# Start-up loads of the length-masked softmax: four whole-slot prefetches instead of three plus one narrowed load, with the Pool loop's semaphore counts rebased

A Trainium2 kernel in Tile, reviewed for correctness before it was run.

## The reference

~~~python
import numpy as np
def setup_inputs():
    batch, heads, seq_q, seq_k = 16, 8, 256, 256
    return {
        "x": np.random.randn(batch, heads, seq_q, seq_k).astype(np.float32),
        "lengths": np.random.randint(seq_k // 2, seq_k, size=batch).astype(np.int32),
    }
def reference(x: np.ndarray, lengths: np.ndarray) -> np.ndarray:
    batch, heads, seq_q, seq_k = x.shape
    result = np.zeros_like(x)
    for b in range(batch):
        length = lengths[b]
        masked = x[b, :, :, :length].copy()
        masked = masked - np.max(masked, axis=-1, keepdims=True)
        exp_masked = np.exp(masked)
        result[b, :, :, :length] = exp_masked / np.sum(exp_masked, axis=-1, keepdims=True)
    return result.astype(np.float32)
import numpy as _np_drawn
_drawn = setup_inputs
def setup_inputs():
    _np_drawn.random.seed(256373062)
    return _drawn()
~~~

## The kernel before

This version passed the check below.

~~~python
from contextlib import ExitStack
import concourse.bass as bass
import concourse.tile as tile
from concourse import bass_utils, mybir
from concourse._compat import with_exitstack
F32 = mybir.dt.float32
BF16 = mybir.dt.bfloat16
I32 = mybir.dt.int32
ALU = mybir.AluOpType
AX = mybir.AxisListType.X
EXP = mybir.ActivationFunctionType.Exp
DVE = mybir.EngineType.DVE
ACT = mybir.EngineType.Activation
POOL = mybir.EngineType.Pool
@with_exitstack
def kernel_body(
    ctx: ExitStack,
    tc: tile.TileContext,
    x: bass.AP,
    lengths: bass.AP,
    out: bass.AP,
):
    nc = tc.nc
    P = nc.NUM_PARTITIONS
    batch, heads, seq_q, seq_k = x.shape
    rows = heads * seq_q
    assert rows % P == 0
    nt = rows // P
    half = nt // 2
    quarter = nt // 4
    x_f = x.rearrange("b h q k -> b (h q) k").rearrange("b (p t) k -> b p t k", p=P)
    out_f = out.rearrange("b h q k -> b (h q) k").rearrange("b (p t) k -> b p t k", p=P)
    slots = 8
    ahead = 3
    assert ahead == 3 and slots == 8 and batch == 16
    def batch_of(pos):
        return pos + 1 if pos < ahead else {ahead: 15, 15: 0}.get(pos, pos)
    widths = list(range(160, 248, 8))
    low = widths[0]
    mid = seq_k // 2
    big = 1.0e30
    def parts(b):
        if b == 0:
            cuts = [0, 2, quarter, half, nt]
        elif b < 8:
            cuts = [0, half, half + quarter, nt]
        elif b < 13 or b == batch - 1:
            cuts = [0, half, nt]
        else:
            cuts = [0, nt]
        return [slice(i, j) for i, j in zip(cuts, cuts[1:])]
    pool = ctx.enter_context(tc.tile_pool(name="all", bufs=1))
    psum = ctx.enter_context(tc.tile_pool(name="psum", bufs=1, space=bass.MemoryType.PSUM))
    xt = pool.tile([P, slots, nt, seq_k], F32, name="xt")
    word64 = pool.tile([1, batch], mybir.dt.int64, name="word64")
    word = word64.bitcast(I32)
    len_b = pool.tile([1, batch], BF16, name="len_b")
    ones = pool.tile([1, P], BF16, name="ones")
    len_f = psum.tile([P, batch], F32, name="len_f")
    len_s = pool.tile([P, batch], F32, name="len_s")
    iota_i = pool.tile([P, seq_k], I32, name="iota_i")
    down = pool.tile([P, seq_k], F32, name="down")
    row_sum = pool.tile([P, batch, nt], F32, name="row_sum")
    inv_sum = pool.tile([P, batch, nt], F32, name="inv_sum")
    warm = pool.tile([P, 1], F32, name="warm")
    seed = pool.tile([1, 2], F32, name="seed")
    sum_low, sum_high = 1.0e-15, 1.0e30
    ones_c = pool.tile([P, 1], BF16, name="ones_c")
    ends = pool.tile([P, 3], F32, name="ends")
    bad = pool.tile([P, 3], BF16, name="bad")
    count = psum.tile([1, 3], F32, name="count")
    redo = pool.tile([1, 1], F32, name="redo")
    redo_bits = redo.bitcast(I32)
    neg_max = pool.tile([P, nt], F32, name="neg_max")
    sum_g = pool.tile([P, nt], F32, name="sum_g")
    inv_g = pool.tile([P, nt], F32, name="inv_g")
    sem = lambda n: ctx.enter_context(nc.semaphore(n))
    s_st = [sem("s_st0"), sem("s_st1")]
    with tc.tile_critical(no_gpsimd_drain=True):
        s_word = sem("s_word")
        s_ones = sem("s_ones")
        s_lenb = sem("s_lenb")
        s_lenf = sem("s_lenf")
        s_ld = [sem(f"s_ld{k}") for k in range(ahead + 1)]
        s_sw = [sem("s_sw0"), sem("s_sw1")]
        s_iota = sem("s_iota")
        s_fill = sem("s_fill")
        s_v = sem("s_v")
        s_min = sem("s_min")
        s_exp = sem("s_exp")
        s_out = sem("s_out")
        s_bad = sem("s_bad")
        s_count = sem("s_count")
        s_redo = sem("s_redo")
        g_ld = sem("g_ld")
        g_v = sem("g_v")
        g_exp = sem("g_exp")
        g_out = sem("g_out")
        g_st = sem("g_st")
        def length(engine, at):
            return nc.values_load(
                at,
                engines=[engine],
                skip_runtime_bounds_check_because="compared with constants, never an address",
            )
        nc.scalar.dma_start(out=word64, in_=lengths[None, :]).then_inc(s_word, 16)
        for h in range(2):
            s = slice(h * half, (h + 1) * half)
            nc.sync.dma_start(out=xt[:, 0, s], in_=x_f[batch_of(0), :, s]).then_inc(s_ld[h], 16)
        for b in range(batch):
            s_b = s_st[b % 2]
            for s in parts(b):
                nc.sync.wait_ge(s_out, 2 * b + (s.stop - 1) // half + 1)
                if b == 0 and s.start == 2:
                    nc.sync.wait_ge(s_min, 3)
                if b >= 2 and s.start == 0:
                    nc.sync.wait_ge(s_b, 64 * (b // 2 + 1))
                nc.sync.dma_start(
                    out=out_f[batch_of(b), :, s, :], in_=xt[:, b % slots, s, :]
                ).then_inc(s_b, 16 * (1 if b == 0 else (s.stop - s.start) // quarter))
        nc.sync.wait_ge(s_st[0], 64 * (batch // 2 + 1))
        def pick(v, b, slot, par, ws):
            if len(ws) == 1:
                w = ws[0]
                nc.gpsimd.dma_start(
                    out=xt[:, slot, :, :w], in_=x_n[:, b, :, :w]
                ).then_inc(s_sw[par], 16)
                return
            m = (len(ws) - 1) // 2
            with nc.gpsimd.If(v <= ws[m]):
                pick(v, b, slot, par, ws[: m + 1])
            with nc.gpsimd.Else():
                pick(v, b, slot, par, ws[m + 1 :])
        x_n = x_f.rearrange("b p t c -> p b t c")
        x_g = x_f.rearrange("b p t c -> p b (t c)")
        o_g = out_f.rearrange("b p t c -> p b (t c)")
        nc.gpsimd.iota(
            iota_i, pattern=[[1, seq_k]], base=0, channel_multiplier=0
        ).then_inc(s_iota, 1)
        nc.gpsimd.memset(ones, 1.0).then_inc(s_ones, 1)
        nc.gpsimd.memset(ones_c, 1.0).then_inc(s_ones, 1)
        for par in range(2):
            nc.gpsimd.memset(seed[:, par : par + 1], 0.0).then_inc(s_st[par], 64)
        nc.gpsimd.wait_ge(s_v, 2)
        def fill(b):
            nc.gpsimd.memset(xt[:, b, :, low:], 0.0).then_inc(s_fill, 1)
        fill(ahead)
        for b in range(1, ahead):
            nc.gpsimd.dma_start(out=xt[:, b], in_=x_f[batch_of(b)]).then_inc(s_ld[b + 1], 16)
        nc.gpsimd.wait_ge(s_word, 16)
        nc.gpsimd.wait_ge(s_fill, 1)
        v_len = length(POOL, word[0:1, 30:31])
        pick(v_len, 15, ahead, 1, [160, 176, 192, 200, 208, 216, 224, seq_k])
        for b in range(ahead + 1, slots):
            fill(b)
        nc.gpsimd.wait_ge(s_fill, slots - ahead)
        with nc.Fori(0, batch // 2 - 2, 1, engines=[POOL]) as q:
            for par in range(2):
                n = 2 * q + (ahead + 1 + par)
                b = n % 15 if par == 1 else n
                v_len = length(POOL, word[0:1, bass.ds(2 * b, 1)])
                with nc.gpsimd.If(q >= 1):
                    nc.gpsimd.wait_ge(s_sw[par], 16 * q + 16 * par)
                    nc.gpsimd.wait_ge(s_st[par], 64 * q)
                if par:
                    with nc.gpsimd.Else():
                        nc.gpsimd.wait_ge(s_sw[par], 16)
                pick(v_len, bass.ds(b, 1), bass.ds(n % slots, 1), par, widths + [seq_k])
        nc.tensor.wait_ge(s_ones, 2)
        nc.tensor.wait_ge(s_lenb, 1)
        nc.tensor.matmul(len_f, lhsT=ones, rhs=len_b, start=True, stop=True).then_inc(s_lenf, 1)
        nc.tensor.wait_ge(s_bad, 3)
        nc.tensor.matmul(count, lhsT=ones_c, rhs=bad, start=True, stop=True).then_inc(s_count, 1)
        v = 0
        def step(ins):
            nonlocal v
            v += 1
            ins.then_inc(s_v, 1)
        nc.vector.wait_ge(s_iota, 1)
        step(
            nc.vector.tensor_scalar(
                out=down, in0=iota_i, scalar1=0.5, scalar2=-big, op0=ALU.add, op1=ALU.mult
            )
        )
        nc.vector.wait_ge(s_word, 16)
        nc.vector.tensor_copy(out=len_b, in_=word[:, ::2]).then_inc(s_lenb, 1)
        nc.vector.wait_ge(s_lenf, 1)
        step(
            nc.vector.tensor_scalar(
                out=len_s, in0=len_f, scalar1=big, scalar2=None, op0=ALU.mult
            )
        )
        nc.vector.wait_ge(s_v, v)
        def clip(b, s, lo, hi):
            t = xt[:, b % slots, s, lo:hi]
            return nc.vector.scalar_tensor_tensor(
                out=t,
                in0=down[:, None, lo:hi].to_broadcast([P, s.stop - s.start, hi - lo]),
                scalar=len_s[:, batch_of(b) : batch_of(b) + 1],
                in1=t,
                op0=ALU.add,
                op1=ALU.min,
            )
        def mask(b, s):
            if b == 0:
                nc.vector.wait_ge(s_ld[s.start // half], 16)
            elif b < ahead:
                nc.vector.wait_ge(s_ld[b + 1], 16)
            else:
                nc.vector.wait_ge(s_sw[b % 2], 16 * ((b - 1) // 2))
            clip(b, s, mid, seq_k).then_inc(s_min, 1)
        def divide(b, h):
            s = slice(h * half, (h + 1) * half)
            nc.vector.wait_ge(s_exp, 2 * b + h + 1)
            step(nc.vector.reciprocal(out=inv_sum[:, b, s], in_=row_sum[:, b, s]))
            nc.vector.wait_ge(s_v, v)
            t = xt[:, b % slots, s, :]
            nc.vector.tensor_tensor(
                out=t,
                in0=t,
                in1=inv_sum[:, b, s, None].to_broadcast([P, half, seq_k]),
                op=ALU.mult,
            ).then_inc(s_out, 1)
        mask(0, slice(0, half))
        mask(0, slice(half, nt))
        for b in range(batch):
            first = b != 1
            if first:
                divide(b, 0)
            if b + 1 < batch:
                mask(b + 1, slice(0, nt))
            if not first:
                divide(b, 0)
            divide(b, 1)
        sums = row_sum.rearrange("p b t -> p (b t)")
        checks = (
            (sums, ALU.max, sum_high, ALU.is_gt),
            (sums, ALU.min, sum_low, ALU.is_lt),
            (len_s, ALU.min, mid * big, ALU.is_lt),
        )
        for k, (values, op, _, _) in enumerate(checks):
            step(nc.vector.tensor_reduce(out=ends[:, k : k + 1], in_=values, op=op, axis=AX))
        nc.vector.wait_ge(s_v, v)
        for k, (_, _, edge, op) in enumerate(checks):
            nc.vector.tensor_scalar(
                out=bad[:, k : k + 1],
                in0=ends[:, k : k + 1],
                scalar1=edge,
                scalar2=None,
                op0=op,
            ).then_inc(s_bad, 1)
        nc.vector.wait_ge(s_count, 1)
        nc.vector.tensor_reduce(out=redo, in_=count, op=ALU.add, axis=AX).then_inc(s_redo, 1)
        g_t = xt[:, 0]
        nc.vector.wait_ge(s_redo, 1)
        v_redo = length(DVE, redo_bits[0:1, 0:1])
        with nc.vector.If(v_redo < 1):
            pass
        with nc.vector.Else():
            with nc.Fori(0, batch, 1, engines=[DVE]) as i:
                nc.vector.wait_ge(g_ld, 16 * i + 16)
                nc.vector.scalar_tensor_tensor(
                    out=g_t,
                    in0=down[:, None, :].to_broadcast([P, nt, seq_k]),
                    scalar=len_s[:, bass.ds(i, 1)],
                    in1=g_t,
                    op0=ALU.add,
                    op1=ALU.min,
                ).then_inc(g_v, 1)
                nc.vector.wait_ge(g_v, 3 * i + 1)
                nc.vector.tensor_reduce(
                    out=neg_max, in_=g_t, op=ALU.max, axis=AX, negate=True
                ).then_inc(g_v, 1)
                nc.vector.wait_ge(g_exp, nt * i + nt)
                nc.vector.reciprocal(out=inv_g, in_=sum_g).then_inc(g_v, 1)
                nc.vector.wait_ge(g_v, 3 * i + 3)
                nc.vector.tensor_tensor(
                    out=g_t,
                    in0=g_t,
                    in1=inv_g[:, :, None].to_broadcast([P, nt, seq_k]),
                    op=ALU.mult,
                ).then_inc(g_out, 1)
        nc.scalar.activation(out=warm, in_=nc.const_aps.tensor(0.0, (P, 1), F32), func=EXP)
        x_h = xt.rearrange("p s (h j) c -> p (s h) j c", h=2)
        sum_h = row_sum.rearrange("p b (h j) -> p (b h) j", h=2)
        def rows(at, i):
            for j in range(half):
                e = x_h[:, at, j, :]
                ins = nc.scalar.activation(out=e, in_=e, func=EXP, accum_out=sum_h[:, i, j])
            ins.then_inc(s_exp, 1)
        nc.scalar.wait_ge(s_min, 1)
        rows(slice(0, 1), slice(0, 1))
        with nc.Fori(1, 2 * batch, 1, engines=[ACT]) as i:
            nc.scalar.wait_ge(s_min, i // 2 + 2)
            rows(bass.ds(i % (2 * slots), 1), bass.ds(i, 1))
        nc.scalar.wait_ge(s_redo, 1)
        a_redo = length(ACT, redo_bits[0:1, 0:1])
        with nc.scalar.If(a_redo >= 1):
            for par in range(2):
                nc.scalar.wait_ge(s_st[par], 64 * (batch // 2 + 1))
            with nc.Fori(0, batch, 1, engines=[ACT]) as i:
                nc.scalar.dma_start(out=g_t, in_=x_g[:, bass.ds(i, 1)]).then_inc(g_ld, 16)
                nc.scalar.wait_ge(g_v, 3 * i + 2)
                with nc.Fori(0, nt, 1, engines=[ACT]) as t:
                    e = g_t[:, bass.ds(t, 1), :]
                    nc.scalar.activation(
                        out=e,
                        in_=e,
                        func=EXP,
                        bias=neg_max[:, bass.ds(t, 1)],
                        accum_out=sum_g[:, bass.ds(t, 1)],
                    ).then_inc(g_exp, 1)
                nc.scalar.wait_ge(g_out, i + 1)
                nc.scalar.dma_start(out=o_g[:, bass.ds(i, 1)], in_=g_t).then_inc(g_st, 16)
                nc.scalar.wait_ge(g_st, 16 * i + 16)
    with tc.tile_critical(no_gpsimd_drain=True):
        nc.sync.wait_ge(s_st[1], 64 * (batch // 2 + 1))
_INS = ['x', 'lengths']
_OUTS = [((16, 8, 256, 256), 'float32')]
def kernel(**inputs):
    import numpy as _np
    import concourse.bacc as _bacc
    import concourse.tile as _tile
    from concourse import mybir as _mybir
    from concourse.bass_utils import run_bass_kernel_spmd as _run
    nc = _bacc.Bacc("TRN2", target_bir_lowering=False, num_devices=1)
    arrays, args = {}, []
    for name in _INS:
        a = _np.ascontiguousarray(inputs[name])
        if a.dtype.kind in "iu":
            a = a.astype(_np.int64)
        arrays[f"in_{name}_dram"] = a
        args.append(nc.dram_tensor(f"in_{name}_dram", a.shape, _mybir.dt.from_np(a.dtype), kind="ExternalInput").ap())
    for i, (shape, dtype) in enumerate(_OUTS):
        dt = _mybir.dt.from_np(_np.dtype(dtype))
        args.append(nc.dram_tensor(f"out_{i}_dram", shape, dt, kind="ExternalOutput").ap())
    with _tile.TileContext(nc) as tc:
        kernel_body(tc, *args)
    r = _run(nc, [arrays], core_ids=[0])
    got = tuple(r.results[0][f"out_{i}_dram"] for i in range(len(_OUTS)))
    return got[0]
~~~

## The change

The kernel streams sixteen batches through eight SBUF slots, and most loads are narrowed to a width chosen at run time from the batch length. This change raises `ahead` from 3 to 4, so position 3 (batch 15) is now fetched whole, like positions 1 and 2, on its own semaphore. The one-off narrowed load, its length read and its private wait go away. Both `s_sw` semaphores then start their first load in the Pool loop, so their counts become the same for the two parities.

~~~diff
--- before.py
+++ after.py
@@ -30,12 +30,12 @@
     quarter = nt // 4
     x_f = x.rearrange("b h q k -> b (h q) k").rearrange("b (p t) k -> b p t k", p=P)
     out_f = out.rearrange("b h q k -> b (h q) k").rearrange("b (p t) k -> b p t k", p=P)
     slots = 8
-    ahead = 3
-    assert ahead == 3 and slots == 8 and batch == 16
+    ahead = 4
+    assert ahead == 4 and slots == 8 and batch == 16
     def batch_of(pos):
-        return pos + 1 if pos < ahead else {ahead: 15, 15: 0}.get(pos, pos)
+        return pos + 1 if pos < ahead - 1 else {ahead - 1: 15, 15: 0}.get(pos, pos)
     widths = list(range(160, 248, 8))
     low = widths[0]
     mid = seq_k // 2
     big = 1.0e30
@@ -147,25 +147,19 @@
         fill(ahead)
         for b in range(1, ahead):
             nc.gpsimd.dma_start(out=xt[:, b], in_=x_f[batch_of(b)]).then_inc(s_ld[b + 1], 16)
         nc.gpsimd.wait_ge(s_word, 16)
-        nc.gpsimd.wait_ge(s_fill, 1)
-        v_len = length(POOL, word[0:1, 30:31])
-        pick(v_len, 15, ahead, 1, [160, 176, 192, 200, 208, 216, 224, seq_k])
         for b in range(ahead + 1, slots):
             fill(b)
         nc.gpsimd.wait_ge(s_fill, slots - ahead)
         with nc.Fori(0, batch // 2 - 2, 1, engines=[POOL]) as q:
             for par in range(2):
-                n = 2 * q + (ahead + 1 + par)
+                n = 2 * q + (ahead + par)
                 b = n % 15 if par == 1 else n
                 v_len = length(POOL, word[0:1, bass.ds(2 * b, 1)])
                 with nc.gpsimd.If(q >= 1):
-                    nc.gpsimd.wait_ge(s_sw[par], 16 * q + 16 * par)
+                    nc.gpsimd.wait_ge(s_sw[par], 16 * q)
                     nc.gpsimd.wait_ge(s_st[par], 64 * q)
-                if par:
-                    with nc.gpsimd.Else():
-                        nc.gpsimd.wait_ge(s_sw[par], 16)
                 pick(v_len, bass.ds(b, 1), bass.ds(n % slots, 1), par, widths + [seq_k])
         nc.tensor.wait_ge(s_ones, 2)
         nc.tensor.wait_ge(s_lenb, 1)
         nc.tensor.matmul(len_f, lhsT=ones, rhs=len_b, start=True, stop=True).then_inc(s_lenf, 1)
@@ -206,9 +200,9 @@
                 nc.vector.wait_ge(s_ld[s.start // half], 16)
             elif b < ahead:
                 nc.vector.wait_ge(s_ld[b + 1], 16)
             else:
-                nc.vector.wait_ge(s_sw[b % 2], 16 * ((b - 1) // 2))
+                nc.vector.wait_ge(s_sw[b % 2], 16 * ((b - ahead) // 2 + 1))
             clip(b, s, mid, seq_k).then_inc(s_min, 1)
         def divide(b, h):
             s = slice(h * half, (h + 1) * half)
             nc.vector.wait_ge(s_exp, 2 * b + h + 1)
~~~

## The check

The check is the build for the chip, then a run in the instruction-level simulator with its race detector on. The run must end, and the outputs must be finite and agree with the reference within bounds. The ways it can end:

A. it passes
B. a data race: two accesses to the same memory (SBUF, PSUM or DRAM) that nothing orders, a PSUM bank conflict among them
C. a semaphore race: a wait that different increments can meet, or an increment or clear that is not ordered with a wait and can change what the wait sees
D. deadlock or hang: instructions wait on each other for ever, whether the build finds the cycle, the simulator stops, or the run times out
E. NaN or inf turns up in an output or on the way
F. wrong values: finite, but they differ from the reference by more than the check allows
G. a read of memory that was never written or still holds another tile's data, or an access out of bounds
H. the build refuses the kernel: no space, an operand or instruction that the hardware rules do not allow, or a check of the builder such as low-precision accumulation
I. the chip stops the program with an error

## The review, before the run

**Order of batches.** `batch_of` gives 1, 2, 3 for positions 0–2, 15 for position 3, 4–14 unchanged and 0 for position 15. This is the old mapping, since the new code tests `ahead - 1`. The loop has `n = 2 * q + (ahead + par)` with q = 0..5, so n runs 4..15. `n % 15` changes only 15 to 0, which agrees with `batch_of`. All sixteen batches are loaded and stored once.

**`s_ld`.** The list has `ahead + 1` = 5 entries. Position 0 uses indices 0 and 1. Positions 1–3 use `s_ld[b + 1]`, that is 2, 3 and 4. Each takes one DMA of 16, and `mask` waits for 16 on the same index. Position 3 now falls in the `elif b < ahead` branch, matching its new producer.

**`s_sw`, producer side.** Before trip q each parity has issued exactly q DMAs. The wait `16 * q` therefore means every earlier one has landed, and no two DMAs share a semaphore in flight. The removed `Else` wait covered the old position-3 load on `s_sw[1]`. At q = 0 nothing is outstanding there now.

**`s_sw`, consumer side.** The wait is `16 * ((b - ahead) // 2 + 1)`.
- b = 4 and 5 give 16.
- b = 6 and 7 give 32.
- b = 14 and 15 give 96, which equals six trips of 16.

No wait is short or beyond reach.

**Slot reuse.** Position n overwrites the slot of n − 8 after `wait_ge(s_st[par], 64 * q)`. For n = 11, q = 3 and the wait is 192: seed 64, position 1 with 64, position 3 with 64. The store of position 5 cannot add early, because sync waits for 192 before issuing it. For n = 8, q = 2 and the wait is 128: seed plus position 0, whose four parts add 16 each. For q = 1 the slots are fresh and the seed satisfies 64.

**Seed against the first store.** The first part of position 0 may add 16 before the seed lands. The other parts wait for `s_min` 3, which needs the load of position 1. Pool issues that load after the seed memsets. This is unchanged.

**Fills.** `fill(4)` and then fills 5, 6 and 7 give four increments, and `wait_ge(s_fill, slots - ahead)` asks for 4. Every narrowed DMA comes after that wait. The dropped `s_fill` wait of 1 ordered the slot-3 memset against its load, and slot 3 no longer has a memset.

**Uninitialised reads.** Slots 4–7 have columns 160–255 zeroed, and the narrowest load covers 0–159. When position 11 reuses slot 3 with a narrower load, the columns past its width hold finite softmax results of position 3. The clip from column 128 sends every column at or past the length to at most −0.5e30, and exp turns that into zero.

**Length word.** Pool still waits `s_word` 16 before any `values_load` in the loop.

**Deadlock.** Pool's first blocking wait, `s_v` 2, depends only on the iota, the ones memsets, the length DMA and the first matmul, all issued earlier. Vector reaches position 3 after three whole loads that wait on no slot. Past Pool's start-up waits on `s_v`, `s_word` and `s_fill`, loads 4–7 need only `s_sw` and the seed. Load 8 adds to these only the stores of position 0. There is no cycle.

**Build.** One more semaphore makes 27 in the kernel, against the 256 on the core, of which some are reserved. An `If` without `Else` was already used for par 0. The new DMA has the form of those for positions 1 and 2.

**Numerics.** The arithmetic is untouched. With normal inputs and lengths of at least 128, the row sums are far inside 1e-15..1e30, so the redo branch stays off.

**Least trust.** The Pool queue at start-up: five DMAs (three whole, two narrowed) may now be in flight, against four before. A narrowed load is 2048 row runs, about 128 per engine over 16 engines. Five loads even of that size are about 640 per engine. A 16 KiB per partition carveout over 16 partitions holds about 1024 sixteen-byte descriptors per engine, so they should fit.

Chances: A 93%, B 1.5%, C 1.5%, D 1.5%, E 0.5%, F 1%, G 0.5%, H 0.4%, I 0.1%.
Forecast: A.

## The result

The version passed the check. It also gave the right result on a Trainium2 chip.

## An earlier try

An earlier version of this change failed with a data race:

~~~text
RaceCondition: Single-core race (core 0)
WRITE(xt_61) without proper synchronization with prior op WRITE(xt_61) which is Pool instruction #11, but this WRITE is only synchronized with Pool instructions through #8. The current op is SDMA packets on SWDGE queue 0 (qPoolDynamic) engines 0,1,2,3,4,5,6,7,8,9,10,11,12,13,14,15 (#2 on engine 0).
Prior Instruction I-186 :  PL Memset wait:S[s_v]>=2 out=[dt.float32@xt_61_set+12448:[[32768, 128], [256, 16], [1, 96]]] mode=Const constant=0  update:S[s_fill]++1
Current Instruction I-189 :  PL DMACopy out=[dt.float32@xt_61_set+12288:[[32768, 128], [1, 4096]]] in=[dt.float32@in_x_dram_set+7864320:[[4096, 128], [1, 4096]]] queue=qPoolDynamic mode=Copy oob_is_err=True cce_op=AluOpType.bypass single_packet=False ant_dge_precooked=False  update:S[s_sw1]+=16
~~~

From that version to this one:

~~~diff
--- before.py
+++ after.py
@@ -31,10 +31,10 @@
     x_f = x.rearrange("b h q k -> b (h q) k").rearrange("b (p t) k -> b p t k", p=P)
     out_f = out.rearrange("b h q k -> b (h q) k").rearrange("b (p t) k -> b p t k", p=P)
     slots = 8
-    ahead = 3
-    assert ahead == 3 and slots == 8 and batch == 16
+    ahead = 4
+    assert ahead == 4 and slots == 8 and batch == 16
     def batch_of(pos):
-        return pos + 1 if pos < ahead else {ahead: 15, 15: 0}.get(pos, pos)
+        return pos + 1 if pos < ahead - 1 else {ahead - 1: 15, 15: 0}.get(pos, pos)
     widths = list(range(160, 248, 8))
     low = widths[0]
     mid = seq_k // 2
@@ -147,21 +147,18 @@
         fill(ahead)
         for b in range(1, ahead):
             nc.gpsimd.dma_start(out=xt[:, b], in_=x_f[batch_of(b)]).then_inc(s_ld[b + 1], 16)
-        nc.gpsimd.dma_start(out=xt[:, ahead], in_=x_f[batch_of(ahead)]).then_inc(s_sw[1], 16)
+        nc.gpsimd.wait_ge(s_word, 16)
         for b in range(ahead + 1, slots):
             fill(b)
         nc.gpsimd.wait_ge(s_fill, slots - ahead)
         with nc.Fori(0, batch // 2 - 2, 1, engines=[POOL]) as q:
             for par in range(2):
-                n = 2 * q + (ahead + 1 + par)
+                n = 2 * q + (ahead + par)
                 b = n % 15 if par == 1 else n
                 v_len = length(POOL, word[0:1, bass.ds(2 * b, 1)])
                 with nc.gpsimd.If(q >= 1):
-                    nc.gpsimd.wait_ge(s_sw[par], 16 * q + 16 * par)
+                    nc.gpsimd.wait_ge(s_sw[par], 16 * q)
                     nc.gpsimd.wait_ge(s_st[par], 64 * q)
-                if par:
-                    with nc.gpsimd.Else():
-                        nc.gpsimd.wait_ge(s_sw[par], 16)
                 pick(v_len, bass.ds(b, 1), bass.ds(n % slots, 1), par, widths + [seq_k])
         nc.tensor.wait_ge(s_ones, 2)
         nc.tensor.wait_ge(s_lenb, 1)
@@ -204,7 +201,7 @@
             elif b < ahead:
                 nc.vector.wait_ge(s_ld[b + 1], 16)
             else:
-                nc.vector.wait_ge(s_sw[b % 2], 16 * ((b - 1) // 2))
+                nc.vector.wait_ge(s_sw[b % 2], 16 * ((b - ahead) // 2 + 1))
             clip(b, s, mid, seq_k).then_inc(s_min, 1)
         def divide(b, h):
             s = slice(h * half, (h + 1) * half)
~~~

## Which parts matter

Each of these was run through the same check:

- the change without its part at lines 151 to 153 (from `nc.gpsimd.wait_ge(s_fill, 1)`) of the kernel before: failed with a data race ("RaceCondition: Single-core race (core 0) / WRITE(xt_61) without proper synchronization with prior op WRITE(xt_61) that updates s_sw1 to 16, but this WRITE only waited on s_sw1 >= 0. Both are SDMA packets (numbered per (queue, engine) ring, over the whole run, in the order their producers registered them): prior is packets on SWDGE queue 0 (qPoolDynamic) engines 0,1,2,3,4,5,6,7,8,9,10,11,12,13,14,15 (#3 on engine 0); current is packets on SWDGE queue 0 (qPoolDynamic) engines 0,1,2,3,4,5,6,7,8,9,10,11,12,13,14,15 (#4 on engine 0): same ring (engine 0), but")
- the change without its part at lines 163 to 167 (from `nc.gpsimd.wait_ge(s_sw[par], 16 * q + 16 * par)`) of the kernel before: deadlocked ("DeadlockException: Deadlock detected! / simulate(): machine quiescent with 19 timeline(s) still parked — deadlock: /   core 0 I-119: parked on SemWait { wait: SyncWait { sync_type: semaphore, id: 118, ant_name: Some("s_out"), wait_mode: sem_ge_imm, wait_value: Some(10), wait_reg: None }, receive_overhead_ns: 0 }")
- the change without its part at lines 210 to 210 (from `nc.vector.wait_ge(s_sw[b % 2], 16 * ((b - 1) // 2))`) of the kernel before: deadlocked ("DeadlockException: Deadlock detected! / simulate(): machine quiescent with 19 timeline(s) still parked — deadlock: /   core 0 I-1242: parked on DeviceAcquire { device: Engine { engine: PE, component: WAIT_STAGE }, role: OTHER, parts: DeviceParts { mask: 65535, mode: 0 } }")

## Why

**Slot 3 has one early writer.** In the new order `fill(ahead)` clears slot 4, and the loop `for b in range(ahead + 1, slots)` clears 5, 6 and 7. The whole load of position 3 is therefore the first write to slot 3, and nothing has to order a memset before it.

The earlier try kept `ahead = 3`. There `fill(3)` cleared columns 160 onward of slot 3, and a whole load of that slot followed with no wait on `s_fill`. The printed offsets show this: slot 3 starts at 3 × 4096 = 12288, and the memset starts at 12448, which is 160 further. The run failed with a data race between those two writes. The Trainium skill's "GPSIMD Engine Reference" says that a Pool instruction's completion gates only what waits on its semaphore, which fits.

**Slots 4 to 7.** Each is cleared and then loaded in the loop. `nc.gpsimd.wait_ge(s_fill, slots - ahead)` asks for 4, and exactly four fills count up. It stands before every narrowed load.

**One load per slot at start-up.** The change must drop the old one-off `pick` for batch 15. With that part left out of the change, `ahead` is 4, so the call writes slot 4 and counts on `s_sw[1]`. The first loop trip, q = 0 with par 0, has n = 4 and writes slot 4 again without a wait on `s_sw[1]`.

The run failed with a data race between packets #3 and #4 on engine 0. Counted from zero, the three whole loads are #0 to #2, the leftover load is #3, and position 4 is #4. Both were on one ring, and that gave no order. The skill's page "DMA: Bandwidth & Descriptors" says the same of two DMAs through one engine.

**The Pool waits on `s_sw`.** Before trip q each parity has issued q loads, so `nc.gpsimd.wait_ge(s_sw[par], 16 * q)` is exact. With the old waits kept, the `Else` at q = 0 with par 1 asks for 16 on `s_sw[1]`. In code order that wait precedes the first DMA that counts on `s_sw[1]`, so Pool waits on its own later instruction.

The run deadlocked with a wait of 10 on `s_out` parked. Ten is the second half of position 4. On Vector, `divide(4, 1)` stands after `mask(5, ...)`, which needs 16 on `s_sw[1]`. So the parked wait on `s_out` follows from Pool's wait.

**The Vector wait on `s_sw`.** The new expression `16 * ((b - ahead) // 2 + 1)` gives 16 for positions 4 and 5, and 96 for 14 and 15, which is six loads per parity. The old one, `16 * ((b - 1) // 2)`, agrees at every even position from 4. At odd ones it asks for one load too many: 32 at position 5 and 112 at position 15, where the semaphore stops at 96.

With the old line kept, the run deadlocked. The printed text names only a parked PE instruction. That the final block is `mask(15, ...)` comes from the counts.

**Reused slots.** `nc.gpsimd.wait_ge(s_st[par], 64 * q)` asks for the seed plus the stores of its parity through position n − 8. For n = 11 that is 192: the seed and positions 1 and 3. A later store cannot fill the count early, because sync waits for the earlier ones of its parity first.

**Batch mapping.** Positions 3 and 15 hold batches 15 and 0 in `batch_of`. Position 3 is loaded through `batch_of`, and the loop's `n % 15` also gives 0 for position 15. Had `batch_of` kept `pos < ahead` with `ahead = 4`, position 4 would be loaded from batch 4 and stored to batch 15. That was not run.

**Not settled.** No run isolates the edits to `ahead` and `batch_of`. Neither run shows whether the fallback pass under `v_redo` was taken. No timing is shown.

## On a chip

The simulator pass did not by itself settle how the chip copes with up to five Pool-queue loads in flight at start-up; the Trainium skill's "Debugging Trainium Hangs" lists too many descriptors for the SBUF carveout on that queue as a cause of a hang. The stated chip result was right, which answers this for that run; that the margin is enough for other lengths or timings rests on nothing shown.

## The review in hindsight

The forecast was right, and two steps decided it. The first was the count of `s_sw` on both sides: "before trip q each parity has issued exactly q DMAs", set against 16 for positions 4 and 5 and 96 for 14 and 15. The runs with the old waits kept deadlocked, so these counts carry the result. The second was the remark that "slot 3 no longer has a memset", which is exactly the access pair on which the earlier try failed.

The place given least trust rests in part on an assumption. The review pointed at descriptor capacity of the Pool queue; its figure of about 1024 descriptors per engine takes one partition of ring for each engine, which neither the kernel nor the runs settle. The runs bear on the rebased semaphore counts instead: with either old wait kept the kernel deadlocked, and on the odd parity the old Vector formula is one load too high. The review counted those correctly but did not say how little separates them from a hang.

## What to carry to other kernels

When a load moves from one semaphore to another, recount every wait on the semaphore it left, producer and consumer, and for each parity separately: here the old consumer formula stayed right for even positions and asked for one load too many at odd ones. When a constant shifts which buffer a start-up step touches, list every early writer of each buffer, memsets included, and find the wait between each pair. In a `tile_critical` section, two DMAs on the same queue that write the same memory, or a memset followed by a DMA from the same engine that writes the same memory, are not ordered by their place in the code, as the race detector judges it.
